# Per-layer embedding gate product split into two passes over half the contraction rows, with a semaphore between the passes

A Trainium2 kernel in raw Bass, reviewed for correctness before it was run.

## The reference

~~~python
import jax, jax.numpy as jnp
from jax import lax
import numpy as np
D_MODEL = 1024
BATCH = 1
SEQ = 1024
DEPTH = 2
N_A_LAYERS = DEPTH // 2
N_B_LAYERS = DEPTH - N_A_LAYERS
POOL_WINDOWS = (2, 4, 8, 16)
N_POOL_GROUPS = len(POOL_WINDOWS)
POOL_GROUP = D_MODEL // N_POOL_GROUPS
HEAD_DIM = 64
N_HEADS = D_MODEL // HEAD_DIM
N_KV_HEADS = 4
GQA_GROUP = N_HEADS // N_KV_HEADS
WINDOW = 128
BLOCK = 128
ROPE_THETA = 10000.0
D_FF = ((8 * D_MODEL + 3 * 256 - 1) // (3 * 256)) * 256
PLE_DIM = 256
RMS_EPS = 1e-6
NEG_INF = -1e30
kernel_name = "yoco_pool_swa_sink_hybrid"
def rms_norm(x, g):
    xf = x.astype(jnp.float32)
    y = xf * lax.rsqrt(jnp.mean(xf * xf, axis=-1, keepdims=True) + RMS_EPS)
    return (y * g.astype(jnp.float32)).astype(x.dtype)
def rope_tables(seq):
    inv = 1.0 / (ROPE_THETA ** (jnp.arange(0, HEAD_DIM, 2, dtype=jnp.float32) / HEAD_DIM))
    ang = jnp.arange(seq, dtype=jnp.float32)[:, None] * inv[None, :]
    return jnp.cos(ang), jnp.sin(ang)
def apply_rope(x, cos, sin):
    xf = x.astype(jnp.float32)
    half = HEAD_DIM // 2
    x1, x2 = xf[..., :half], xf[..., half:]
    c = cos[None, :, None, :]
    s = sin[None, :, None, :]
    return jnp.concatenate([x1 * c - x2 * s, x2 * c + x1 * s], axis=-1).astype(x.dtype)
def multiscale_pool(x, w_pool, pool_scale):
    b, s, _ = x.shape
    xf = x.astype(jnp.float32).reshape(b, s, N_POOL_GROUPS, POOL_GROUP)
    cs = jnp.cumsum(xf, axis=1)
    t = jnp.arange(s)
    pooled = []
    for g, w in enumerate(POOL_WINDOWS):
        csg = cs[:, :, g]
        lower = jnp.concatenate([jnp.zeros((b, w, POOL_GROUP), jnp.float32), csg[:, :s - w]], axis=1)
        cnt = jnp.minimum(t + 1, w).astype(jnp.float32)[None, :, None]
        pooled.append((csg - lower) / cnt - xf[:, :, g])
    pooled = jnp.stack(pooled, axis=2).astype(x.dtype)
    y = jnp.einsum('bsgc,gcd->bsgd', pooled, w_pool).reshape(b, s, D_MODEL)
    return y * pool_scale
def sliding_window_sink_attention(q, k, v, sinks):
    b, s = q.shape[0], q.shape[1]
    nb = s // BLOCK
    qb = q.reshape(b, nb, BLOCK, N_KV_HEADS, GQA_GROUP, HEAD_DIM)
    def band(t):
        tb = t.reshape(b, nb, BLOCK, N_KV_HEADS, HEAD_DIM)
        prev = jnp.concatenate([jnp.zeros_like(tb[:, :1]), tb[:, :-1]], axis=1)
        return jnp.concatenate([prev, tb], axis=2)
    kb, vb = band(k), band(v)
    scores = jnp.einsum('bnqkgd,bnskd->bnkgqs', qb, kb).astype(jnp.float32) * (HEAD_DIM ** -0.5)
    blk = jnp.arange(nb)[:, None, None] * BLOCK
    qpos = blk + jnp.arange(BLOCK)[None, :, None]
    kpos = blk - BLOCK + jnp.arange(2 * BLOCK)[None, None, :]
    diff = qpos - kpos
    valid = (diff >= 0) & (diff < WINDOW) & (kpos >= 0)
    scores = jnp.where(valid[None, :, None, None], scores, NEG_INF)
    sink = sinks.astype(jnp.float32).reshape(N_KV_HEADS, GQA_GROUP)[None, None, :, :, None, None]
    sink = jnp.broadcast_to(sink, scores.shape[:-1] + (1,))
    probs = jax.nn.softmax(jnp.concatenate([scores, sink], axis=-1), axis=-1)[..., :-1]
    out = jnp.einsum('bnkgqs,bnskd->bnqkgd', probs.astype(v.dtype), vb)
    return out.reshape(b, s, N_HEADS * HEAD_DIM)
def swiglu(x, w_gate, w_up, w_down):
    return (jax.nn.silu(x @ w_gate) * (x @ w_up)) @ w_down
def setup_inputs(seed: int = 0) -> dict:
    key = jax.random.key(seed)
    ks = jax.random.split(key, 20)
    f32 = jnp.float32
    def nrm(k, shape, fan_in):
        return jax.random.normal(k, shape, f32) * (fan_in ** -0.5)
    def gain(k, shape):
        return 1.0 + 0.05 * jax.random.normal(k, shape, f32)
    return {
        "x": jax.random.normal(ks[0], (BATCH, SEQ, D_MODEL), f32),
        "p": jax.random.normal(ks[1], (DEPTH, BATCH, SEQ, PLE_DIM), f32),
        "mix_pre_g": gain(ks[2], (DEPTH, D_MODEL)),
        "mix_post_g": gain(ks[3], (DEPTH, D_MODEL)),
        "ffn_pre_g": gain(ks[4], (DEPTH, D_MODEL)),
        "ffn_post_g": gain(ks[5], (DEPTH, D_MODEL)),
        "pool_w": nrm(ks[6], (N_A_LAYERS, N_POOL_GROUPS, POOL_GROUP, POOL_GROUP), POOL_GROUP),
        "pool_scale": 1.0 + 0.1 * jax.random.normal(ks[7], (N_A_LAYERS, D_MODEL), f32),
        "kv_norm_g": gain(ks[8], (D_MODEL,)),
        "w_k": nrm(ks[9], (D_MODEL, N_KV_HEADS * HEAD_DIM), D_MODEL),
        "w_v": nrm(ks[10], (D_MODEL, N_KV_HEADS * HEAD_DIM), D_MODEL),
        "w_q": nrm(ks[11], (N_B_LAYERS, D_MODEL, N_HEADS * HEAD_DIM), D_MODEL),
        "w_o": nrm(ks[12], (N_B_LAYERS, N_HEADS * HEAD_DIM, D_MODEL), N_HEADS * HEAD_DIM),
        "sinks": 0.5 * jax.random.normal(ks[13], (N_B_LAYERS, N_HEADS), f32),
        "w_ff_gate": nrm(ks[14], (DEPTH, D_MODEL, D_FF), D_MODEL),
        "w_ff_up": nrm(ks[15], (DEPTH, D_MODEL, D_FF), D_MODEL),
        "w_ff_down": nrm(ks[16], (DEPTH, D_FF, D_MODEL), D_FF),
        "ple_norm_g": gain(ks[17], (DEPTH, D_MODEL)),
        "w_ple_gate": nrm(ks[18], (DEPTH, D_MODEL, D_MODEL), D_MODEL),
        "w_ple_proj": nrm(ks[19], (DEPTH, PLE_DIM, D_MODEL), PLE_DIM),
    }
def reference(x, p, mix_pre_g, mix_post_g, ffn_pre_g, ffn_post_g, pool_w, pool_scale,
              kv_norm_g, w_k, w_v, w_q, w_o, sinks, w_ff_gate, w_ff_up, w_ff_down,
              ple_norm_g, w_ple_gate, w_ple_proj):
    b, s, _ = x.shape
    cos, sin = rope_tables(s)
    h = x
    k_shared = None
    v_shared = None
    for i in range(DEPTH):
        hn = rms_norm(h, mix_pre_g[i])
        if i < N_A_LAYERS:
            m = multiscale_pool(hn, pool_w[i], pool_scale[i])
        else:
            j = i - N_A_LAYERS
            q = apply_rope((hn @ w_q[j]).reshape(b, s, N_HEADS, HEAD_DIM), cos, sin)
            m = sliding_window_sink_attention(q, k_shared, v_shared, sinks[j]) @ w_o[j]
        h = h + rms_norm(m, mix_post_g[i])
        f = swiglu(rms_norm(h, ffn_pre_g[i]), w_ff_gate[i], w_ff_up[i], w_ff_down[i])
        h = h + rms_norm(f, ffn_post_g[i])
        gate = jax.nn.sigmoid(rms_norm(h, ple_norm_g[i]) @ w_ple_gate[i])
        h = h + (p[i] @ w_ple_proj[i]) * gate
        if i == N_A_LAYERS - 1:
            hk = rms_norm(h, kv_norm_g)
            k_shared = apply_rope((hk @ w_k).reshape(b, s, N_KV_HEADS, HEAD_DIM), cos, sin)
            v_shared = (hk @ w_v).reshape(b, s, N_KV_HEADS, HEAD_DIM)
    return h
_drawn_inputs = setup_inputs
def setup_inputs(seed=0):
    import zlib
    import numpy as np
    out = dict(_drawn_inputs(seed))
    spreads = {}
    factors = {'sinks': 8.0, 'ple_norm_g': 6.444}
    for name, (base, spread) in spreads.items():
        noise = np.random.default_rng([zlib.crc32(name.encode()), seed]).standard_normal(out[name].shape)
        drawn = base * np.exp(spread * noise) if base else spread * noise
        out[name] = __import__('jax').numpy.asarray(drawn.astype(out[name].dtype))
    for name, factor in factors.items():
        out[name] = (out[name] * factor).astype(out[name].dtype)
    return out
~~~

## The kernel before

This version passed the check below.

Parts that the change does not touch are left out, as marked.

~~~python
from contextlib import ExitStack
import numpy as np
import concourse.bass as bass
from concourse import mybir
P = 128
F32 = mybir.dt.float32
F32R = mybir.dt.float32r
BF16 = mybir.dt.bfloat16
ALU = mybir.AluOpType
ACT = mybir.ActivationFunctionType
AX = mybir.AxisListType
D = 1024
SEQ = 1024
TILES = SEQ // P
PAIRS = TILES // 2
KD = D // P
HALF = 512
HEAD = 64
HEADS = D // HEAD
KV_HEADS = 4
GQA = HEADS // KV_HEADS
WINDOWS = (2, 4, 8, 16)
LONGEST = max(WINDOWS)
D_FF = 2816
GROUP = 256
GROUPS = D_FF // GROUP
PLE = 256
EPS = 1e-6
NEG = -2.0 ** 103
SLOTS = 6
ORDER = ("A11", "S3", "S2", "A12", "S1", "A22", "S4")
ORDER_FIRST = ("A11", "A12", "S3", "S2", "S1", "A22", "S4")
ORDER_LAST = ("A11", "S3", "S2", "A12", "A22", "S1", "S4")
def constants():
# ... lines 35 to 46 left out
    out = {
# ... lines 48 to 50 left out
        "turned_cos": np.tile(np.cos(turned_angle), (4, 1)) * HEAD ** -0.5,
        "turned_sin": np.tile(np.concatenate([-np.sin(turned_angle), np.sin(turned_angle)]), (2, 1)) * HEAD ** -0.5,
# ... lines 53 to 59 left out
def trunk(nc, I, out):
    ctx = ExitStack()
    with ctx:
        credited = []
        def sem(name):
            return ctx.enter_context(nc.semaphore(name))
# ... lines 66 to 84 left out
        def sb(name, shape, dt=F32):
            return ctx.enter_context(nc.sbuf_tensor(name, shape, dt))
        def region(name, elements, *uses):
            views = {}
            for use in uses:
                with ExitStack() as inner:
                    for n, shape, dt in use:
                        views[n] = inner.enter_context(nc.sbuf_tensor(n, shape, dt))
# ... lines 93 to 99 left out
        H_VIEWS = region("H_or_query_weights", TILES * D, [("H", [P, TILES * D], F32)],
                         weights("w_q0", [P, KD, GROUP]) + weights("w_q1", [P, KD, GROUP]))
        H = H_VIEWS["H"]
        KIB = 256
# ... lines 104 to 107 left out
        PIECES = [P, 4, 4, P]
        FORM = [P, 4, P]
        GAIN_VIEWS = region("gain_or_late_activations", D, [("gain", [P, D], F32)], [("act_late", [P, 2, HALF], F32)])
        gain, ACT_LATE = GAIN_VIEWS["gain"], GAIN_VIEWS["act_late"]
        Z = region("Z", 186 * KIB,
# ... lines 113 to 163 left out
        A = B = DD = E = Z
# ... lines 165 to 178 left out
        ps = ctx.enter_context(nc.psum_tensor("ps", [P, 8, HALF], F32))
        def banks(b, n=2):
            return ps[:, b:b + n, :].rearrange("p b c -> p (b c)")
        spill = nc.dram_tensor("residual_spill", (2, P, TILES * D), F32, kind="Internal").ap()
# ... lines 183 to 203 left out
        def load_unit(sp, base, j, src, g=0):
# ... lines 205 to 207 left out
            sp.dma_start(shape_of(src, slot), src).then_inc(loaded(base, j)[0], 16)
        def cut_hi(act, base, j, dst, g=0, columns=slice(0, D)):
            s, value = loaded(base, j, g)
            act.wait_ge(s, value)
# ... lines 212 to 244 left out
        TURN = ("xn", "turned", "hi", "lo")
        MEAN = ("ssum", "mean", "rstd")
        POST = ("ssum2", "mean2", "rstd2", "scaled", "added")
        EMBED = ("p_hi", "p_lo")
        S = {}
# ... lines 250 to 263 left out
        def tile(i, p):
            return bass.ds((2 * i + p) * D, D)
        def square_sum(act, s, i, p, ready=None):
            act.wait_ge(s["turned"][p], s.free("turned", i))
            if ready:
# ... lines 269 to 281 left out
        def scaled(dve, s, i, p):
            dve.wait_ge(s["rstd"][p], s.done("rstd", i))
            dve.tensor_scalar(xn[p][:, :], H[:, tile(i, p)], rstd[p], None, ALU.mult).then_inc(s["xn"][p], 1)
        def turn(pe, s, i, p):
            pe.wait_ge(s["xn"][p], s.done("xn", i))
            t_banks_read(pe, s, i, p)
# ... lines 288 to 301 left out
        def slot_lo(dve, s, i, p):
            turned_lo(dve, s, i, p, xt_hi[p][:, :, :], xt_lo[p][:, :, :])
        def staggered(eng, parts, before=(), after=(), head=True, tail=True, unrolled=False):
            def run(parts, i, p, which=lambda d: True):
                for d, work in parts:
                    n = p + d
# ... lines 308 to 331 left out
        def at_first(work):
            return lambda i, p: work(i, p) if isinstance(i, int) and i == 0 and p == 0 else None
        def at_tile(n, work):
            return lambda i, p: work(i, p) if 2 * i + p == n else None
        def not_last(work):
            return lambda i, p: None if isinstance(i, int) and i == PAIRS - 1 and p == 1 else work(i, p)
        def not_first(work):
            return lambda i, p: None if isinstance(i, int) and i == 0 and p == 0 else work(i, p)
        def over_pairs(eng, body):
            body(0, False)
            with eng.Fori(1, PAIRS - 1) as i:
                body(i, False)
            body(PAIRS - 1, True)
        def add_post(dve, s, i, p):
            src = banks(2 + 2 * p)
# ... lines 347 to 351 left out
        FN = {e: sem_c(f"ffn_norm_{e}") for e in ("ssum", "mean", "rstd", "xn", "turned", "hi", "lo", "raw")}
# ... lines 353 to 385 left out
        xb = {n: (Z[f"{n}_hi"], Z[f"{n}_lo"]) for n in ("b11", "b21", "b22", "t1", "t2", "t3", "t4")}
        t_raw = [None] + [Z[f"t{n}_raw"] for n in range(1, 5)]
        t_step = sem_c("ffn_form_step")
        def piece(x, j):
# ... lines 390 to 434 left out
        def output_squares(act, s, i, p):
# ... lines 436 to 439 left out
            elif isinstance(i, int) and i == PAIRS - 1 and p == 1:
                act.wait_ge(FN["ssum"], done(TILES - 3))
            act.activation(squares(int(s is not S["pool"]), 2 * i + p), banks(2 + 2 * p), ACT.Square, scale=D ** -0.5,
                           accum_out=ssum2[p]).then_inc(s["ssum2"][p], 1)
        ple_added = [sem_c(f"ple{n}_added") for n in range(2)]
        post_added = [sem_c(f"ffn{n}_post_added") for n in range(2)]
        def row_load(eng, dst, src, s):
            eng.dma_start(dst[:, :], src.partition_broadcast(P)).then_inc(s, 16)
        gain_columns = {name: [gain[:, 8 * n + k:8 * n + k + 1] for k in range(KD)] for n, name in enumerate(("kv", "q"))}
        def column_load(eng, name, src):
            n = ("kv", "q").index(name)
            eng.dma_start(gain[:, 8 * n:8 * n + 8], src.rearrange("(k p) -> p k", p=P), allow_slow_non_contiguous=True).then_inc(gain_loaded, 16)
        GAIN = {"ffn0": 1, "ple0": 2, "kv": 3, "q": 4, "ffn1": 5, "ple1": 6}
        POSTG = {"pool": 1, "ffn0": 2, "o": 3, "ffn1": 4}
        w_pool = (B["w_pool_hi"], B["w_pool_lo"])
        s_pool = S["pool"]
        def pool_band(pe, i, p):
# ... lines 457 to 462 left out
            for c in range(KD):
                w = c // 2
                band = B["band_first"] if first else B["band_inner"]
                o = banks(0)[:, c * P:(c + 1) * P]
                last = pe.matmul(o, pool_xn[p][:, c * P:(c + 1) * P], band[:, w, :], start=True, stop=first)
                if not first:
                    last = pe.matmul(o[:, 0:LONGEST], pool_xn[1 - p][:, c * P:(c + 1) * P], B["band_before"][:, w, :],
                                     start=False, stop=True)
            last.then_inc(s["turned"][p], 1)
            if first:
                for w in range(12):
                    pe.matmul(ps[:, 6, 0:P], B["band_first"][:, w % 4, :], B["band_first"][:, w % 4, :], start=True, stop=True)
        def pool_square_sum(act, i, p):
            s = s_pool
# ... lines 477 to 480 left out
        def pool_normed(act, i, p):
            s = s_pool
            if p == 0:
                act.wait_ge(s["turned"][1], s.free("turned", i))
            elif not isinstance(i, int) or i > 0:
                act.wait_ge(s["turned"][0], s.done("turned", i))
            act.wait_ge(s["rstd"][p], s.done("rstd", i))
            act.activation(pool_xn[p][:, :], H[:, tile(i, p)], ACT.Copy, scale=rstd[p]).then_inc(s["xn"][p], 1)
        W = {n: (Z[f"{n.lower()}_hi"], Z[f"{n.lower()}_lo"]) for n in ORDER}
        X = {"A11": xb["b11"], "S3": xb["t3"], "S2": xb["t2"], "A12": xb["b21"], "S1": xb["t1"], "A22": xb["t4"],
             "S4": xb["b22"]}
        W_RAW = {n: Z[f"{n.lower()}_raw"] for n in ORDER + ("A21",)}
        m7, up0_last, act_late = Z["m7"], Z["up0_last"], ACT_LATE
        QUARTER = 2 * P
# ... lines 495 to 500 left out
        DA, DA_LAST = act_forms("d"), act_forms("e")
        wd_hi, wd_lo, wd_raw = Z["wd_hi"], Z["wd_lo"], Z["wd_raw"]
        DB = {"A11": 0, "S3": 1, "A12": 2, "S4": 3, "S1": 4, "S2": 5, "A22": 6}
        DOWN = (("S3", 0, 7), ("A11", 0, 4), ("A11", 1, 3), ("S3", 1, 6), ("A12", 0, 4), ("S2", 0, 5), ("A12", 1, 3),
                ("S2", 1, 7), ("S1", 0, 5), ("A22", 0, 6), ("S1", 1, 7), ("S4", 0, 5), ("A22", 1, 3), ("S4", 1, 7))
        ADDS = (("S3", 0, 1, 0), ("S3", 0, 1, 1), ("S3", 1, 1, 0), ("S3", 1, 1, 1), ("A12", 0, 0, 0), ("A12", 1, 0, 0),
                ("S1", 0, 1, 1), ("A22", 0, 1, 0), ("S1", 1, 1, 1), ("S4", 0, 0, 1), ("A22", 1, 1, 0), ("S4", 1, 0, 1))
        F = {
# ... lines 509 to 524 left out
        PRODUCTS, SUMMED = len(DOWN), len(ADDS)
        SUMS = ("S3", "S1", "S2", "S4")
# ... lines 527 to 543 left out
        def ready(name, L, g, t):
# ... lines 545 to 548 left out
            if t == 1:
                if name in early and not (isinstance(g, int) and g == 0):
                    return F["form"]["pool"], pool + 7 * g - 3 + early.index(name) + 1
                return F["form"]["vector"], vector + 7 * g + 7 + (early + late).index(name) + 1
            return ((F["form"]["vector"], vector + 7 * g + 7 + early.index(name) + 1) if name in early else
                    (F["form"]["pool"], pool + 7 * g - 7 + late.index(name) + 1))
        def summed(name, L, g, t):
# ... lines 556 to 558 left out
            if t == 1:
                if name != "S4" and not (isinstance(g, int) and g == 0):
                    return F["form_sum"]["pool"], pool + 4 * g + 1 + SUMS.index(name) + 1
                return F["form_sum"]["vector"], vector + 4 * g + SUMS.index(name) + 1
# ... lines 563 to 583 left out
        def ffn_load_tile(sp, L, g, t):
            if not is_first(g, t):
                ffn_load_after(sp, "S4", "a12", L, g, t, preceding(g, t))
            if not is_last(g, t):
                n = following(g, t)
                ffn_load_after(sp, "A11", "a11", L, *n, (g, t))
                sp.wait_ge(*summed("S4", L, g, t))
                ffn_load(sp, "A21", "a21", L, *n)
                for name, source in (("S3", "a11"), ("S2", "a22"), ("A12", "a12"), ("S1", "a22")):
                    ffn_load_after(sp, name, source, L, *n, (g, t))
            if t == 0 and not is_first(g, t):
                ffn_load_down(sp, L, g)
            if not is_last(g, t):
                ffn_load_after(sp, "A22", "a22", L, *n, (g, t))
        def ffn_product(pe, name, L, g, t):
# ... lines 599 to 601 left out
            for k in range(4):
                w, x = [y[:, k, :] for y in W[name]], [y[:, :, k, :] for y in X[name]]
                pe.matmul(ps[:, bank, :], w[0], x[0], start=fresh and k == 0, stop=False, skip_group_check=not fresh)
                pe.matmul(ps[:, bank, :], w[0], x[1], start=False, stop=False, skip_group_check=not fresh)
                last = pe.matmul(ps[:, bank, :], w[1], x[0], start=False, stop=k == 3, skip_group_check=not fresh)
            last.then_inc(F["product"], 1)
        def ffn_pe_prime(pe, form, *primed):
            for bank in primed:
                pe.matmul(ps[:, bank, :], W[form][0][:, 0, :], X[form][0][:, :, 0, :], start=True, stop=True)
        def keep_busy(pe, count, bank):
            for _ in range(count):
                pe.matmul(ps[:, bank, 0:P], ident[:, :], ident[:, :], start=True, stop=True)
        def ffn_pe_first(pe, L):
            g, t, s = 0, 0, S[("pool", "o")[L]]
# ... lines 616 to 641 left out
        def ffn_pe_tile(pe, L, g, t):
# ... lines 643 to 658 left out
            if t == 0:
                ffn_pe_down(pe, L, g - 1, 1, (g, t))
            if not is_last(g, t):
                ffn_product(pe, "A22", L, g, t)
            pe.wait_ge(F["up1"], 1 + n + 1)
            ffn_product(pe, "S4", L, g, t)
        def ffn_pe_down(pe, L, g, h, beside, during=None):
            u, late = half_of(L, g, h), isinstance(g, int) and g == GROUPS - 1 and h == 1
            formed = (F["late_form"], 4 * L) if late else (F["d_form"], 4 * (u - L))
            for name, j, bank in DOWN:
# ... lines 669 to 686 left out
                fresh = name in ("A11", "S3")
                rows_, b = slice(j * P, (j + 1) * P), DB[name]
                a = [x[:, rows_] for x in (DA_LAST if late else DA)[name]]
                pe.matmul(ps[:, bank, :], a[0], wd_hi[:, b, :], start=fresh, stop=False, skip_group_check=not fresh)
                pe.matmul(ps[:, bank, :], a[0], wd_lo[:, b, :], start=False, stop=False, skip_group_check=not fresh)
                pe.matmul(ps[:, bank, :], a[1], wd_hi[:, b, :], start=False, stop=True, skip_group_check=not fresh
                          ).then_inc(F["down"], 1)
                if during:
                    during(name, j)
        D_COPIED = (("A12", 0), ("A12", 1), ("S1", 0), ("S1", 1))
# ... lines 697 to 735 left out
        def wd_his(act, L, g, batches):
            r = GROUPS * L + g
            for b in batches:
                act.wait_ge(F["wd_sum"], 4 * r + (2, 2, 3, 4)[b])
                slots = slice(2 * b, min(2 * b + 2, 7))
                act.activation(wd_hi[:, slots, :], wd_raw[:, slots, :], ACT.Copy).then_inc(F["wd_hi"], 1)
        def gate_silu(act, L, g, t, h):
# ... lines 743 to 765 left out
        def ffn_act_first(act, L):
# ... lines 767 to 777 left out
            for m in (3, 2):
                t_hi(m, slice(0, 3))
            fn_raw(act, L, PAIRS - 1, 1)
            for m in (3, 2):
                t_hi(m, slice(3, 4))
            t_hi(1, slice(0, 4))
            form_hi(act, "A22", L, g, t)
            copy_m7(act, L, g, t)
            t_hi(4, slice(0, 4))
            copy_u(act, L, g, t)
            form_hi(act, "S4", L, g, t)
# ... lines 789 to 818 left out
        def ffn_act_second(act, L, g):
# ... lines 820 to 827 left out
            copy_u(act, L, g, t)
            if not is_last(g, t):
                form_hi(act, "A11", L, *n)
            gate_silu(act, L, g, t, 0)
            if not is_last(g, t):
                form_hi(act, "S3", L, *n)
        def form_sum(eng, name, L, g, t):
# ... lines 835 to 872 left out
        def wd_los(dve, L, g, batches):
            r = GROUPS * L + g
            for b in batches:
                slots = slice(2 * b, min(2 * b + 2, 7))
                dve.wait_ge(F["wd_hi"], 4 * r + b + 1)
                if b == 0:
# ... lines 879 to 887 left out
        def up_second_half(dve, L, g, t):
            dve.wait_ge(F["product"], nth("S1", L, g, t))
            dve.wait_ge(F["copied"], nth_copy(1, L, g, t))
            if is_first(g, t):
                dve.wait_ge(FN["xn"], done(TILES * L + TILES - 1))
            if not isinstance(g, int) or g > 0:
                dve.wait_ge(F["d_form"], 4 * (half_of(L, g, 0) - L))
            dve.tensor_tensor(act_late[:, t, :], ps[:, 1, :], m7[:, :], ALU.add).then_inc(F["up1"], 1)
# ... lines 896 to 910 left out
        def d_sums(eng, L, g, h, forms=range(4)):
# ... lines 912 to 919 left out
            for k in forms:
                if k == 0:
                    eng.wait_ge(F["act"], 1 + 2 * tau(L, g, 1) + h + 1)
                    if not late:
                        eng.wait_ge(F["down"], PRODUCTS * (u + 1))
                    eng.tensor_tensor(s3, a11, a21, ALU.subtract).then_inc(made, 1)
# ... lines 926 to 933 left out
        def d_los(eng, L, g, h):
# ... lines 935 to 953 left out
            eng.tensor_tensor(s4[1][:, :], s4[2][:, :], s4[0][:, :].bitcast(F32), ALU.subtract).then_inc(form, 1)
        def d_adds(dve, L, g, h, first_group=False, between=None):
            u, bank_of, begun = half_of(L, g, h), {x[:2]: x[2] for x in DOWN}, set()
            for k, (name, j, q, c) in enumerate(ADDS):
                dve.wait_ge(F["down"], nth_down(name, j, u))
                n = 4 * h + 2 * q + j
                dst, src = H[:, n * D + c * HALF:n * D + (c + 1) * HALF], ps[:, bank_of[name, j], :]
                if first_group and (n, c) not in begun:
                    begun.add((n, c))
                    dve.tensor_copy(dst, src).then_inc(F["summed"], 1)
# ... lines 964 to 967 left out
        def ffn_dve_first(dve, L):
# ... lines 969 to 980 left out
            fn_fourth_form(dve, L, TILES - 2)
            t_lo(3, slice(0, 3), 1, last)
            dve.wait_ge(FN["hi"], done(TILES * L + TILES - 1))
            fn_two_forms(dve, L, TILES - 1)
            t_lo(3, slice(3, 4), 3, last + 1).then_inc(F["t"], 1)
            fn_second_form(dve, L, TILES - 1)
            fn_fourth_form(dve, L, TILES - 1)
            if L == 0:
                form_lo(dve, "S2", L, g, t)
            t_lo(2, slice(0, 4), 4, last + 4).then_inc(F["t"], 1)
            if L == 0:
                form_lo(dve, "S1", L, g, t)
            t_lo(1, slice(0, 4), 5, last + 4).then_inc(F["t"], 1)
            form_lo(dve, "A22", L, g, t)
            t_lo(4, slice(0, 4), 6, last + 4).then_inc(F["t"], 1)
            fn_b22_lo(dve, L, TILES - 1)
            form_lo(dve, "S4", L, g, t)
# ... lines 998 to 1026 left out
        def ffn_dve_second(dve, L, g):
# ... lines 1028 to 1034 left out
            form_lo(dve, "S4", L, g, t)
            if not is_last(g, t):
                form_lo(dve, "A11", L, *n)
                form_sum(dve, "S3", L, *n)
# ... lines 1039 to 1047 left out
            times_up(dve, L, g, t, 0)
            form_sum(dve, "S1", L, *n)
            form_sum(dve, "S2", L, *n)
            form_lo(dve, "S3", L, *n)
            d_sums(dve, L, g, 0)
        def ffn_post_act(act, L, j):
            f, n0 = F, TILES * L
            act.wait_ge(f["summed"], nth_add((9, 11, 7, 10)[j % 4], half_of(L, GROUPS - 1, j // 4)))
            if n0 + j >= 1:
                act.wait_ge(f["mean2"], n0 + j)
            if j == 3:
                act.wait_ge(F["down"], PRODUCTS * (half_of(L, GROUPS, 0) + 1))
            junk = Z["ffn_junk" if j < 3 else "late_junk"]
            act.activation(junk[:, :], H[:, j * D:(j + 1) * D], ACT.Square, scale=D ** -0.5,
                           accum_out=ssum2[0]).then_inc(f["ssum2"], 1)
        def ffn_post_rms(pool, L, j):
            f, n0 = F, TILES * L
            pool.wait_ge(f["ssum2"], n0 + j + 1)
            if n0 + j >= 1:
                pool.wait_ge(f["rstd2"], n0 + j)
            pool.tensor_tensor(mean2[0], ssum2[0], eps, ALU.add).then_inc(f["mean2"], 1)
            pool.wait_ge(f["mean2"], n0 + j + 1)
            if n0 + j >= 1:
                pool.wait_ge(f["scaled"], n0 + j)
            pool.tensor_tensor(rstd2[0], mean2[0], minus_half, ALU.pow).then_inc(f["rstd2"], 1)
        def ffn_post(dve, L, j):
            f, n0 = F, TILES * L
            Hj = H[:, j * D:(j + 1) * D]
            dve.wait_ge(f["rstd2"], n0 + j + 1)
            dve.wait_ge(post_gain_loaded, 16 * POSTG[f"ffn{L}"])
            dve.scalar_tensor_tensor(out=Hj, in0=Hj, scalar=rstd2[0], in1=post_gain[:, :],
                                     op0=ALU.mult, op1=ALU.mult).then_inc(f["scaled"], 1)
            dve.wait_ge(f["back"][j], 16 * (L + 1))
            dve.wait_ge(f["scaled"], n0 + j + 1)
            dve.tensor_tensor(Hj, Hj, Z[f"back{j}"][:, :], ALU.add).then_inc(post_added[L], 1)
        def of_tile(work, L):
            return lambda i, p: work(L, 2 * i + p)
        w_pg = (Z["w_ple_gate_hi"], Z["w_ple_gate_lo"])
        w_pp = (Z["w_ple_proj_hi"], Z["w_ple_proj_lo"])
        pT = [(Z[f"pT{p}_hi"], Z[f"pT{p}_lo"]) for p in range(2)]
        p_raw = [Z[f"p_raw{p}"] for p in range(2)]
        ple_sig = E["ple_sig"]
        G = {
            "gate": [sem_c(f"ple_gate_ready{c}") for c in range(2)],
            "proj": sem_c("ple_proj_ready0"),
            "sig": [sem_c(f"ple_sigmoid_done{c}") for c in range(2)],
            "prod": [sem_c(f"ple_gated{c}") for c in range(2)],
        }
        def ple_pe(pe, L, i, p):
            g, s, t = G, S[f"ple{L}"], TILES * L + 2 * i + p
            pe.wait_ge(s["lo"][p], s.done("lo", i))
            first_tile = isinstance(i, int) and i == 0 and p == 0
            def gate(c, k):
                return product(pe, ps[:, 2 + 2 * p + c, :], [x[p][:, k, :] for x in (xt_hi, xt_lo)],
                               [x[:, k, c * HALF:(c + 1) * HALF] for x in w_pg], k == 0, k == KD - 1)
            if first_tile:
                for k in range(KD):
                    pe.wait_ge(w_ready, BASE[f"ple{L}"] + k + 1)
                    for c in range(2):
                        last = gate(c, k)
                        if k == KD - 1:
                            last.then_inc(g["gate"][c], 1)
                    if k == KD // 2 - 1:
                        turn(pe, s, 0, 1)
            else:
                for c in range(2):
                    if not isinstance(i, int) or i > 0:
                        pe.wait_ge(g["sig"][c], free(t - 1))
                    for k in range(KD):
                        last = gate(c, k)
                    last.then_inc(g["gate"][c], 1)
                    if c == 0 and 2 * i + p + 1 < TILES:
                        turn(pe, s, i + (p + 1) // 2, 1 - p)
            pe.wait_ge(s["p_lo"][p], s.done("p_lo", i))
            pe.wait_ge(w_ready, BASE[f"ple{L}"] + 10)
            for c in range(2):
                pe.wait_ge(g["prod"][c], free(t))
                for k in range(2):
                    last = product(pe, ps[:, 6 + c, :], [x[:, k, :] for x in pT[p]],
                                   [x[:, k, c * HALF:(c + 1) * HALF] for x in w_pp], k == 0, k == 1)
                last.then_inc(g["proj"] if c == 0 else s["used"][p], 1)
        def ple_act(act, L, i, p):
            g, t = G, TILES * L + 2 * i + p
            for c in range(2):
                act.wait_ge(g["gate"][c], done(t))
                act.wait_ge(g["prod"][c], free(t))
                act.activation(ple_sig[:, c, :], ps[:, 2 + 2 * p + c, :], ACT.Sigmoid).then_inc(g["sig"][c], 1)
        def ple_dve(dve, L, i, p):
            g, s, t = G, S[f"ple{L}"], TILES * L + 2 * i + p
            dve.wait_ge(ple_added[L], 1 + 2 * (2 * i + p))
            for c in range(2):
                dve.wait_ge(g["sig"][c], done(t))
                if c == 0:
                    dve.wait_ge(g["proj"], done(t))
                else:
                    dve.wait_ge(s["used"][p], s.done("used", i))
                dve.tensor_tensor(tmp[:, c * HALF:(c + 1) * HALF], ps[:, 6 + c, :], ple_sig[:, c, :],
                                  ALU.mult).then_inc(g["prod"][c], 1)
            for c in range(2):
                dve.wait_ge(g["prod"][c], done(t))
                dst = H[:, bass.ds((2 * i + p) * D + c * HALF, HALF)]
                dve.tensor_tensor(dst, dst, tmp[:, c * HALF:(c + 1) * HALF], ALU.add).then_inc(ple_added[L], 1)
        def p_load(sp, L, i, p):
            s = S[f"ple{L}"]
            sp.wait_ge(s["p_lo"][p], s.free("p_lo", i))
            sp.dma_start(p_raw[p][:, :, :], I["pT"][L].rearrange("(k c) t -> c k t", c=P)[:, :, bass.ds((2 * i + p) * P, P)]
                         ).then_inc(p_loaded[p], 16)
        def p_hi(act, L, i, p):
            s = S[f"ple{L}"]
            act.wait_ge(p_loaded[p], 16 * (L * PAIRS + i) + 16)
            act.wait_ge(s["used"][p], s.free("used", i))
            act.activation(pT[p][0][:, :, :], p_raw[p][:, :, :], ACT.Copy).then_inc(s["p_hi"][p], 1)
        def p_lo(dve, L, i, p):
            s = S[f"ple{L}"]
            dve.wait_ge(s["p_hi"][p], s.done("p_hi", i))
            dve.tensor_tensor(pT[p][1][:, :, :], p_raw[p][:, :, :], pT[p][0][:, :, :].bitcast(F32),
                              ALU.subtract).then_inc(s["p_lo"][p], 1)
        w_kv = (B["w_kv_hi"], B["w_kv_lo"])
# ... lines 1166 to 1176 left out
        def kv_hi(act, i, p):
            if not isinstance(i, int) or i > 0:
                act.wait_ge(turned_moved[p], moved(i))
            slot_hi(act, s_kv, i, p)
        def kv_pe(pe, i, p):
# ... lines 1182 to 1184 left out
            for k in range(KD):
                last = product(pe, ps[:, 2 + p, :], [x[p][:, k, :] for x in (xt_hi, xt_lo)],
                               [x[:, k, :] for x in w_kv], k == 0, k == KD - 1)
            last.then_inc(s["used"][p], 1)
# ... lines 1189 to 1230 left out
        Q_STEPS = [(2 * g + s, h) for g in range(KV_HEADS) for h in range(2) for s in range(2)]
        LAST_Q = len(Q_STEPS) - 1
        def q_bank(n):
            return ps[:, 4 + n % 4, :]
        def q_other(n):
            return tmp[:, (n % 2) * HALF:(n % 2 + 1) * HALF] if n < 12 else H[:, (n % 2) * HALF:(n % 2 + 1) * HALF]
        def q_kept(n):
            return q_raw[:, n % 2, :] if n < 14 else H[:, D + (n % 2) * HALF:D + (n % 2 + 1) * HALF]
        def q_pe(pe, n):
            b, h = Q_STEPS[n]
# ... lines 1241 to 1268 left out
        def q_times_cos(dve, n):
            h = Q_STEPS[n][1]
            dve.wait_ge(q_copied, done(n))
            if n == 0:
                dve.wait_ge(q_tables, 16 + 32)
            dve.tensor_tensor(q_bank(n), q_bank(n), turned_cos[:, h * HALF:(h + 1) * HALF], ALU.mult).then_inc(rope_step, 1)
        def q_rotated(dve, n):
            b, h = Q_STEPS[n]
            dve.wait_ge(q_swapped[n % 2], 16 + 64 * (n // 2 + 1))
            dve.tensor_tensor(q_other(n), q_other(n), turned_sin[:, h * HALF:(h + 1) * HALF], ALU.mult).then_inc(rope_step, 1)
            dve.wait_ge(rope_step, 5 * TILES + 2 * n + 2)
            dve.tensor_tensor(qo[:, 4 * h:4 * h + 4, b * P:(b + 1) * P], q_bank(n).rearrange("p (t c) -> p t c", c=P),
# ... lines 1281 to 1296 left out
        STEPS_A = TILES * KV_HEADS
# ... lines 1298 to 1305 left out
        def scores(pe, n):
# ... lines 1307 to 1310 left out
            for m in range(GQA):
                half = slice(HEAD * (m % 2), HEAD * (m % 2 + 1))
                k = GQA // 2 * g + m // 2
                last = pe.matmul(ps[:, 2 * par + m % 2, (m // 2) * 256:(m // 2 + 1) * 256].rearrange("p (b c) -> p b c", b=2),
                                 qo[half, t, k * P:(k + 1) * P], kT[half, t:t + 2, g, :], start=True, stop=True)
            last.then_inc(at_scores, 1)
        at_selected, at_sink, at_copied = [sem(f"att_{x}") for x in ("selected", "sink_placed", "p_copied")]
# ... lines 1318 to 1338 left out
        def softmax_row_max(dve, n):
            dve.wait_ge(at_sink, n + 1)
            dve.tensor_reduce(neg_max[n % 2], with_sink(n), AX.X, ALU.max, negate=True).then_inc(at_neg_max, 1)
        def softmax_max(dve, n):
            softmax_select(dve, n)
# ... lines 1344 to 1354 left out
        def softmax_recip(dve, n):
            gs = slice(GQA * (n % 4), GQA * (n % 4 + 1))
            dve.wait_ge(at_probs, n + 1)
            dve.reciprocal(recip[:, gs], sums[:, gs]).then_inc(at_recip, 1)
        def softmax_norm(pool, n):
            g = n % 4
            gs = slice(GQA * g, GQA * (g + 1))
            by_head = probs[g][:, :].rearrange("p (h k) -> p h k", h=GQA)[:, :, 0:P]
            pool.wait_ge(at_recip, n + 1)
# ... lines 1364 to 1423 left out
        EARLY, CUT_AHEAD = 3, 6
        def o_hi(act, i, p):
# ... lines 1426 to 1428 left out
            act.wait_ge(s_o["used"][p], s_o.free("used", i))
            act.activation(xt_hi[p][:, :, :].rearrange("p k c -> p (k c)"),
                           qo[:, bass.ds(2 * i + p, 1), :].rearrange("p a b -> p (a b)"), ACT.Copy).then_inc(s_o["hi"][p], 1)
        def o_lo(dve, i, p):
            dve.wait_ge(s_o["hi"][p], s_o.done("hi", i))
            dve.tensor_tensor(xt_lo[p][:, :, :].rearrange("p k c -> p (k c)"),
                              qo[:, bass.ds(2 * i + p, 1), :].rearrange("p a b -> p (a b)"),
                              xt_hi[p][:, :, :].rearrange("p k c -> p (k c)").bitcast(F32), ALU.subtract
                              ).then_inc(s_o["lo"][p], 1)
        o_first = (Z["o_first_hi"], Z["o_first_lo"])
# ... lines 1439 to 1446 left out
        def o_product(pe, x, p, c, k):
            return product(pe, ps[:, 2 + 2 * p + c, :], [y[:, k, :] for y in x],
                           [y[:, k, c * HALF:(c + 1) * HALF] for y in w_o], k == 0, k == KD - 1)
        def o_pe_first(pe, blocks):
            for k in blocks:
# ... lines 1452 to 1459 left out
        def o_pe(pe, i, p):
# ... lines 1461 to 1464 left out
            for c in range(2):
                for k in range(KD):
                    last = o_product(pe, (xt_hi[p], xt_lo[p]), p, c, k)
                if c == 0 and 2 * i + p >= 2:
                    fn_turn(pe, 1, i - 1, p)
# ... lines 1470 to 1472 left out
        def _(sp):
# ... lines 1474 to 1554 left out
            def turned_out(t):
                i, p = t // 2, t % 2
                sp.wait_ge(S["kv"]["lo"][p], S["kv"].done("lo", i))
                for x, dst in zip((xt_hi, xt_lo), x_turned):
                    sp.dma_start(dst[:, t, :, :].bitcast(F32), x[p][:, :, :].bitcast(F32)).then_inc(turned_moved[p], 16)
            def q_load(j):
# ... lines 1561 to 1613 left out
        def _(pool):
# ... lines 1615 to 1645 left out
            staggered(pool, [(3, rms("pool")), (0, first_sums(0)), (-1, fn(0)), (0, rms_post("pool"))],
                      tail=False, unrolled=True)
            ffn(0)
            staggered(pool, [(2, rms("ple0")), (3, post(0))], after=[(2, rms("kv"))], head=False, unrolled=True)
            for p in range(2):
                pool.wait_ge(S["ple0"]["used"][p], S["ple0"].done("used", PAIRS - 1))
# ... lines 1652 to 1664 left out
            ffn(1)
            staggered(pool, [(2, rms("ple1")), (3, post(1))], head=False, unrolled=True)
        @block.scalar
        def _(act):
            def gain_row(name, src):
                row_load(act, gain, src, gain_loaded)
            act.dma_start(B["pool_gain"][:, 0:KD], I["mix_pre_g"][0].rearrange("(k p) -> p k", p=P),
                          allow_slow_non_contiguous=True).then_inc(pool_gain_loaded, 16)
            def first_forms(L):
                return at_tile(TILES - 3, lambda i, p: [form_hi(act, n, L, 0, 0) for n in ("A11", "A12")])
# ... lines 1675 to 1683 left out
            staggered(act, [(1, lambda i, p: slot_hi(act, s, i, p)), (2, lambda i, p: pool_normed(act, i, p)),
# ... lines 1685 to 1688 left out
                            (-2, lambda i, p: fn_hi(act, 0, i, p)), (0, first_forms(0))],
                      tail=False, unrolled=True)
            def ffn(L):
                s_ple = S[f"ple{L}"]
# ... lines 1693 to 1700 left out
                def gate_cut(k):
                    cut_hi(act, BASE[f"ple{L}"], k, w_pg[0][:, k, :])
                def tile_squares(p):
                    act.wait_ge(post_added[L], 1 + p + 1)
# ... lines 1705 to 1739 left out
            def ple(L):
# ... lines 1741 to 1750 left out
                staggered(act, [(1, lambda i, p: slot_hi(act, s, i, p)), (1, lambda i, p: p_hi(act, L, i, p)),
                                (2, lambda i, p: square_sum(act, s, i, p, ready)),
                                (3, of_tile(lambda L, j: ffn_post_act(act, L, j), L)), (0, cuts),
                                (0, lambda i, p: ple_act(act, L, i, p))],
                          after=kv_parts if L == 0 else (), head=False, unrolled=True)
            def both_gains(i, p):
                for par in range(2):
# ... lines 1758 to 1762 left out
            def kv_cuts(i, p):
                n = 2 * i + p
                if n == 0:
                    cut_hi(act, BASE["mask"], 0, mask[:, 0, :], columns=slice(0, 2 * P))
                if n in (4, 5):
                    q_cut_hi(act, n - 4)
# ... lines 1769 to 1775 left out
            ple(0)
            staggered(act, kv_parts, head=False, unrolled=True)
            def o_cut_hi(k):
                cut_hi(act, BASE["o"], k, w_o[0][:, k, :])
# ... lines 1780 to 1809 left out
            staggered(act, [(0, at_first(o_gain)), (0, at_first(o_cuts)), (1, not_first(lambda i, p: o_hi(act, i, p))),
# ... lines 1811 to 1813 left out
                            (0, first_forms(1))],
                      tail=False, unrolled=True)
            ffn(1)
            ple(1)
        @block.vector
        def _(dve):
            def first_forms(L):
                return at_tile(TILES - 3, lambda i, p: [form_lo(dve, n, L, 0, 0) for n in ("A11", "A12")])
            def fn_parts(L):
                return lambda i, p: fn_lo(dve, L, i, p) if 2 * i + p >= 4 else None
            def fn_late_parts(L):
                return lambda i, p: fn_fourth_form(dve, L, 2 * i + p) if 2 * i + p >= 4 else fn_lo(dve, L, i, p)
# ... lines 1826 to 1845 left out
            staggered(dve, [(-1, at_first(rows_ready)), (-1, lambda i, p: add_post(dve, s, i, p)),
                            (1, at_first(pool_cut)),
                            (1, lambda i, p: slot_lo(dve, s, i, p)), (1, at_first(pool_cut_lo)),
                            (-2, fn_parts(0)), (-1, lambda i, p: fn_normed(dve, 0, i, p)),
                            (-2, fn_late_parts(0)), (0, first_forms(0))], tail=False, unrolled=True)
            def ffn(L):
                s_before, s_ple = S[("pool", "o")[L]], S[f"ple{L}"]
# ... lines 1853 to 1858 left out
                ffn_dve_second(dve, L, 0)
                ffn_dve_tile(dve, L, 1, first_group=True)
                ffn_dve_second(dve, L, 1)
                with dve.Fori(2, last) as g:
# ... lines 1863 to 1866 left out
                def gate_cut(k):
                    cut_lo(dve, BASE[f"ple{L}"], k, *[w[:, k, :] for w in w_pg])
                def between(k):
                    if k == 3:
# ... lines 1871 to 2047 left out
_INS = ["x", "mix_pre_g", "mix_post_g", "ffn_pre_g", "ffn_post_g", "pool_w", "pool_scale", "kv_norm_g", "w_k", "w_v",
        "w_q", "w_o", "sinks", "w_ff_gate", "w_ff_up", "w_ff_down", "ple_norm_g", "w_ple_gate", "w_ple_proj"]
def kernel(**inputs):
# ... lines 2051 to 2059 left out
    I = {}
    for name, a in arrays.items():
        I[name] = nc.dram_tensor(f"in_{name}", a.shape, _mybir.dt.from_np(a.dtype), kind="ExternalInput").ap()
    out = nc.dram_tensor("out_0", (1, SEQ, D), F32, kind="ExternalOutput").ap()
# ... lines 2064 to 2067 left out
~~~

## The change

For every tile after the first, the gate product of the per-layer embedding runs as 64-row matmuls in place of 128-row ones. One column half of the output uses rows 0–63 while the other uses rows 64–127, in separate PSUM banks, so that the two row groups of the array can work side by side. A second pass swaps the row halves and completes both sums. A new semaphore holds the second pass until the first has finished, and the transpose for the next tile fills the gap between them.

~~~diff
--- before.py
+++ after.py
@@ -1089,11 +1089,22 @@
         ple_sig = E["ple_sig"]
         G = {
             "gate": [sem_c(f"ple_gate_ready{c}") for c in range(2)],
             "proj": sem_c("ple_proj_ready0"),
+            "half": sem("ple_gate_half_rows_done"),
             "sig": [sem_c(f"ple_sigmoid_done{c}") for c in range(2)],
             "prod": [sem_c(f"ple_gated{c}") for c in range(2)],
         }
+        def gate_rows(pe, p, upper, begin):
+            last = [None, None]
+            for k in range(KD):
+                for n, (a, b) in enumerate(((0, 0), (0, 1), (1, 0))):
+                    for c in range(2):
+                        rows_ = slice(64 * upper[c], 64 * upper[c] + 64)
+                        x, w = (xt_hi, xt_lo)[a][p], w_pg[b]
+                        last[c] = pe.matmul(ps[:, 2 + 2 * p + c, :], x[rows_, k, :], w[rows_, k, c * HALF:(c + 1) * HALF],
+                                            start=begin and k == 0 and n == 0, stop=not begin and k == KD - 1 and n == 2)
+            return last
         def ple_pe(pe, L, i, p):
             g, s, t = G, S[f"ple{L}"], TILES * L + 2 * i + p
             pe.wait_ge(s["lo"][p], s.done("lo", i))
             first_tile = isinstance(i, int) and i == 0 and p == 0
@@ -1112,13 +1123,15 @@
             else:
                 for c in range(2):
                     if not isinstance(i, int) or i > 0:
                         pe.wait_ge(g["sig"][c], free(t - 1))
-                    for k in range(KD):
-                        last = gate(c, k)
+                for last in gate_rows(pe, p, (0, 1), True):
+                    last.then_inc(g["half"], 1)
+                if 2 * i + p + 1 < TILES:
+                    turn(pe, s, i + (p + 1) // 2, 1 - p)
+                pe.wait_ge(g["half"], 2 * (t - L))
+                for c, last in enumerate(gate_rows(pe, p, (1, 0), False)):
                     last.then_inc(g["gate"][c], 1)
-                    if c == 0 and 2 * i + p + 1 < TILES:
-                        turn(pe, s, i + (p + 1) // 2, 1 - p)
             pe.wait_ge(s["p_lo"][p], s.done("p_lo", i))
             pe.wait_ge(w_ready, BASE[f"ple{L}"] + 10)
             for c in range(2):
                 pe.wait_ge(g["prod"][c], free(t))
~~~

## The check

The check is the build for the chip, then a run in the instruction-level simulator with its race detector on. The run must end, and the outputs must be finite and agree with the reference within bounds. The ways it can end:

A. it passes
B. a data race: two accesses to the same memory (SBUF, PSUM or DRAM) that nothing orders, a PSUM bank conflict among them
C. a semaphore race: a wait that different increments can meet, or an increment or clear that is not ordered with a wait and can change what the wait sees
D. deadlock or hang: instructions wait on each other for ever, whether the build finds the cycle, the simulator stops, or the run times out
E. NaN or inf turns up in an output or on the way
F. wrong values: finite, but they differ from the reference by more than the check allows
G. a read of memory that was never written or still holds another tile's data, or an access out of bounds
H. the build refuses the kernel: no space, an operand or instruction that the hardware rules do not allow, or a check of the builder such as low-precision accumulation
I. the chip stops the program with an error

## The review, before the run

**Row tiles and banks (highest risk).** In pass one, `gate_rows(pe, p, (0, 1), True)` puts rows 0–63 into bank `2+2p` and rows 64–127 into bank `3+2p`. Pass two swaps the rows. The Trainium skill's PSUM page says two TensorE writes from different row tiles into one bank and quadrant collide, so the passes must be ordered. `pe.wait_ge(g["half"], 2 * (t - L))` does that. Both last matmuls of pass one increment, and each bank sees one row tile per pass.

**Count of `half`.** It is a plain `sem`, so it starts at 0. Tile 0 of each layer takes the other branch.
- L=0, tile n: 2n increments so far, wait 2n.
- L=1, tile n: 14+2n increments so far, wait 2(8+n−1) = 14+2n.

The count is exact for both layers. No later increment can be issued before the wait, since PE is both producer and waiter.

**Accumulation.** `start` is set once per bank, at k=0, n=0 of pass one. `stop` is set once, at the end of pass two. The two open groups lie in different banks. The turn in between appears to use the T banks, apart from 2–5. The first-tile branch already keeps two groups open across a turn. The three hi/lo terms over 8 blocks and both row halves cover each product once, so only the summation order changes.

**Bank reuse.** Both `sig` waits now come before pass one, with the same value `free(t - 1)`. They cover tile t−2, the last user of these banks.

The doubtful case is t=1 and t=9, where `i == 0` means no wait. Bank 5 is now written before `turn` of tile 2, where formerly it was written after it. Its last FFN reader is `("S4", 0, 0, 1)`, entry 9 of `ADDS`. Tile 0 already overwrites bank 3, whose last reader is `("A22", 1, 1, 0)`, entry 10. The old version therefore ordered DVE's entry 10 before PE's tile 0. Entry 9 precedes it on DVE, so bank 5 is free by tile 1.

**Deadlock.** The turn of t+1 now precedes `gate[0]` of t as well as `gate[1]`. It could already not depend on `gate[1]`. `ple_act` and `ple_dve` each handle c=0 and c=1 contiguously, so work queued after them already depended on `gate[1]`. The earlier `sig[1]` wait is also safe. ACT issues `ple_act(t-2)` before `slot_hi(t)`, and PE has already waited for `lo` of t.

**Operand lifetime.** `xt_hi[p]` and `xt_lo[p]` are released by `s["used"][p]` on the last projection matmul, which still follows every gate matmul. MATMULs complete in program order, as the Trainium skill's TensorE page states.

**Readers.** `gate[c]` sits on the last pass-two matmul for bank c, and all pass-two matmuls of that bank share one row tile. ACT reads the bank only after `done(t)`.

**Shapes and operand rules.** The lhsT is 64×128 and the moving operand 64×512, both starting at partition 0 or 64. `scores` already issues 64-row matmuls at both halves with 128 output partitions, and it also alternates banks by half. Those operands look like plain fp32, while `xt_hi` and `w_pg` appear to be float32r. A builder rule against row-tiled float32r would be new here, but nothing shown states one.

**Resources.** One more semaphore is taken out of the 256 on the core, of which some are reserved. The kernel uses many and the full count is not visible.

**Least trust.** The place is the row-half switch inside one bank, together with float32r on half the array. The wait closes the first, and the second rests on the `scores` precedent.

Chances: A 81%, B 5%, C 1%, D 2%, E 1%, F 2%, G 1%, H 6%, I 1%.

Forecast: A

## The result

The version passed the check. It also gave the right result on a Trainium2 chip.

## An earlier try

An earlier version of this change failed with a data race:

~~~text
PsumBankConflict: PSUM bank conflict (core 0): PE WRITE(ps) and the earlier PE WRITE(ps) both use PSUM bank 4, partitions 0-31, and nothing orders them: the earlier instruction is PE instruction #3308 and engine PE is only synchronized with PE instructions through #3225. PSUM collision: two Tensor Engine matmuls from different row tiles (stationary operands at SBUF partitions 0 and 64, tiling mode 64x128) write the same PSUM bank quadrant (partitions 0-127 and 0-127) without ordering. The PE array runs different row tiles of one tiling mode concurrently; on trn2 this is NRT error 1004 (PSUM_COLLISION) at 4 or more fp32 columns per matmul and silently wrong sums at 1-2 columns. Order the two with a semaphore wait, or put them on different banks. (neuron-cc's scheduler fences such pairs, in a pass concourse does not run; Tile serializes the accesses to each PSUM bank.)
Prior Instruction I-8434 :  PE Matmult out=[dt.float32@ps_set+2048:[[4096, 128], [1, 512]]] in=[dt.float32r@w_ple_gate_hi_set+7168:[[8192, 64], [1, 512]], dt.float32r@xt1_lo_set+896:[[1024, 64], [1, 128]]] start_tensor_calc=False stop_tensor_calc=False tile_size=(64, 128) tile_position=(0, 0) 
[cut]
~~~

From that version to this one:

~~~diff
--- before.py
+++ after.py
@@ -1084,18 +1084,19 @@
             return lambda i, p: work(L, 2 * i + p)
         w_pg = (Z["w_ple_gate_hi"], Z["w_ple_gate_lo"])
         w_pp = (Z["w_ple_proj_hi"], Z["w_ple_proj_lo"])
         pT = [(Z[f"pT{p}_hi"], Z[f"pT{p}_lo"]) for p in range(2)]
         p_raw = [Z[f"p_raw{p}"] for p in range(2)]
         ple_sig = E["ple_sig"]
         G = {
             "gate": [sem_c(f"ple_gate_ready{c}") for c in range(2)],
             "proj": sem_c("ple_proj_ready0"),
+            "half": sem("ple_gate_half_rows_done"),
             "sig": [sem_c(f"ple_sigmoid_done{c}") for c in range(2)],
             "prod": [sem_c(f"ple_gated{c}") for c in range(2)],
         }
         def gate_rows(pe, p, upper, begin):
             last = [None, None]
             for k in range(KD):
                 for n, (a, b) in enumerate(((0, 0), (0, 1), (1, 0))):
                     for c in range(2):
                         rows_ = slice(64 * upper[c], 64 * upper[c] + 64)
@@ -1117,23 +1118,23 @@
                         last = gate(c, k)
                         if k == KD - 1:
                             last.then_inc(g["gate"][c], 1)
                     if k == KD // 2 - 1:
                         turn(pe, s, 0, 1)
             else:
                 for c in range(2):
                     if not isinstance(i, int) or i > 0:
                         pe.wait_ge(g["sig"][c], free(t - 1))
-                gate_rows(pe, p, (0, 1), True)
+                for last in gate_rows(pe, p, (0, 1), True):
+                    last.then_inc(g["half"], 1)
                 if 2 * i + p + 1 < TILES:
                     turn(pe, s, i + (p + 1) // 2, 1 - p)
-                else:
-                    keep_busy(pe, 1, 0)
+                pe.wait_ge(g["half"], 2 * (t - L))
                 for c, last in enumerate(gate_rows(pe, p, (1, 0), False)):
                     last.then_inc(g["gate"][c], 1)
             pe.wait_ge(s["p_lo"][p], s.done("p_lo", i))
             pe.wait_ge(w_ready, BASE[f"ple{L}"] + 10)
             for c in range(2):
                 pe.wait_ge(g["prod"][c], free(t))
                 for k in range(2):
                     last = product(pe, ps[:, 6 + c, :], [x[:, k, :] for x in pT[p]],
                                    [x[:, k, c * HALF:(c + 1) * HALF] for x in w_pp], k == 0, k == 1)
~~~

## Which parts matter

Each of these was run through the same check:

- the change without its part at lines 1116 to 1120 (from `for k in range(KD):`) of the kernel before: passed the check

## Why

The riskiest place is the change of row half inside one PSUM bank. In pass one, `gate_rows(pe, p, (0, 1), True)` writes bank `2+2p` from rows 0–63 and bank `3+2p` from rows 64–127. Pass two, with `(1, 0)`, writes the same two banks from the opposite halves. Within a pass, each bank sees one row tile only.

The two passes are ordered by `last.then_inc(g["half"], 1)` on the last matmul of each bank, and by `pe.wait_ge(g["half"], 2 * (t - L))` before pass two.

The earlier try decides this point. It had the same `gate_rows` and the same turn between the passes, but no `half` semaphore, and it failed with `PsumBankConflict` on bank 4. The prior instruction reads `xt1_lo` at offset 896, which is 7·128, and `w_ple_gate_hi` at 7168, which is 7·1024. So it is k=7, term lo·hi, c=0, p=1, at `tile_position=(0, 0)`: the last matmul of pass one on bank `2+2·1`. The other access comes from partition 64, as pass two's matmuls on that bank do.

PE program order and the PE work in between (the turn, or `keep_busy` on the last tile) did not count as an order between them. That try also differed by `keep_busy(pe, 1, 0)` on the last tile, but this writes bank 0 and the message names bank 4. The printed text does not say which odd tile was reported.

The count holds because tile 0 of each layer takes the other branch. In layer 0, tile n has made 2n increments by the wait, and the value is 2n. In layer 1, `t` is 8+n, the total is 14+2n, and 2·(8+n−1) is the same.

By arithmetic, `2 * t` would ask for 18 at layer 1's tile 1, where only 16 exist, and PE would wait for its own later increments (not run). A value too low, such as `2 * (t - 1)` in layer 0, would let tile 1 pass at 0 and bring the conflict back (not run).

Accumulation holds because `start=begin and k == 0 and n == 0` fires once per bank, in pass one. A start in pass two as well would clear the written bits, and the first half of the rows would be overwritten (not run). The two sums that are open together lie in different banks.

Bank reuse holds because both waits `pe.wait_ge(g["sig"][c], free(t - 1))` now stand before pass one. Where `i == 0` skips them, tile 1 writes bank 5 earlier than before. Its last reader in the feed-forward part is entry 9 of `ADDS`. Tile 0 already overwrites bank 3, which entry 10 reads, so the old order covers entry 9 too.

The half-array operands are legal: the earlier try's message shows `float32r` operands at `tile_size=(64, 128)`, so the build had accepted them.

The run with a part left out restores the old loop body. It leaves `gate_rows` unused and `half` neither incremented nor waited on. Its pass shows only that the extra semaphore and helper do no harm.

The evidence does not settle whether a single increment on the last matmul of pass one would satisfy the detector, (not run), or whether the change is faster (no timing is shown). The body of `turn` and the counting helpers are partly left out, so their side rests on the pass itself.

## On a chip

The PSUM page of the Trainium skill says that the chip does not arbitrate such collisions: the run ends with error 1004, or with silently wrong sums when very few columns are written, so the order has to come from the kernel. A simulator pass alone leaves open how half-array `float32r` matmuls overlap and are timed on silicon, about which nothing is shown. For values, the reported right result on a Trainium2 chip answers the question for the run that was made.

## The review in hindsight

The review was right, and the deciding step was to name the row-tile change first: "so the passes must be ordered. `pe.wait_ge(g["half"], 2 * (t - L))` does that." It then counted the semaphore for both layers, including the tile that skips the branch. The earlier try shows that this was the live hazard, and the pass of this version shows that the wait cures it.

The bank 5 argument for the tiles without a `sig` wait was also sound. It leaned on the fact that the old version already ordered a later reader of another bank.

One weakness is real but did no harm. For `float32r` on half the array, the review said "the second rests on the `scores` precedent", after saying that those operands "look like plain fp32". A precedent in another dtype shows that 64-row matmuls at both halves are allowed, but not that `float32r` ones are. The earlier try's message, with `float32r` operands at `tile_size=(64, 128)`, is what settles it. The modest chance given to H fitted that gap.

## What to carry to other kernels

When a product is split over the contraction rows, check every PSUM bank for writes from two different row tiles. PE program order did not order them for the detector, nor did the other PE work issued in between. In this kernel a semaphore did, raised by the last matmul of each bank in the first pass and waited on by PE itself. Then count that semaphore over every trip, including trips that take another branch and the totals carried from one layer to the next.
